# A change to a kernel

A Trainium2 kernel in Tile for eight cores. Each change is traced through the code before it is run; then its result is given, and at the end why.

## The inputs

From the reference program:

~~~python
D_MODEL = 1024
BATCH = 1
SEQ = 1024
DEPTH = 1
GRID_W = 64
CTX_LEN = 256
HEAD_DIM = 64
N_Q_HEADS = 8
N_KV_HEADS = 2
Q_PER_KV = N_Q_HEADS // N_KV_HEADS
ATTN_WIDTH = N_Q_HEADS * HEAD_DIM
KV_WIDTH = N_KV_HEADS * HEAD_DIM
WINDOW = 128
BLOCK = 128
ROPE_BASE = 10000.0
ROPE_PAIRS = HEAD_DIM // 4
CONV_WIDTH = D_MODEL // 2
CONV_K = 3
PEER_HEADS = 8
PEER_KEY_DIM = 256
PEER_N_KEYS = 128
PEER_N_EXPERTS = PEER_N_KEYS * PEER_N_KEYS
PEER_TOPK = 16
PEER_CHUNK = 128
N_MOD = 6
EPS = 1e-6
NEG_INF = -1e30
PROJ_SIZES = (ATTN_WIDTH, KV_WIDTH, KV_WIDTH, CONV_WIDTH, CONV_WIDTH, CONV_WIDTH, D_MODEL, D_MODEL)
PROJ_WIDTH = sum(PROJ_SIZES)
PROJ_SPLITS = tuple(int(s) for s in np.cumsum(PROJ_SIZES)[:-1])
KV_START = ATTN_WIDTH
KV_END = ATTN_WIDTH + 2 * KV_WIDTH
kernel_name = "hybrid_swa_shortconv_peer_dit_layer"
_drawn_inputs = setup_float32
def setup_float32(seed: int = 0) -> dict:
    key = jax.random.key(0)
    ks = jax.random.split(key, 19)
    def nrm(k, shape, s):
        return jax.random.normal(k, shape, jnp.float32) * s
    return {
        "x": nrm(ks[0], (BATCH, SEQ, D_MODEL), 1.0),
        "c": nrm(ks[1], (BATCH, D_MODEL), 1.0),
        "ctx": nrm(ks[2], (BATCH, CTX_LEN, D_MODEL), 1.0),
        "c_ctx": nrm(ks[3], (D_MODEL,), 1.0),
        "w_mod": nrm(ks[4], (DEPTH, D_MODEL, N_MOD * D_MODEL), D_MODEL ** -0.5),
        "b_mod": nrm(ks[5], (DEPTH, N_MOD * D_MODEL), 0.02),
        "norm1_g": 1.0 + nrm(ks[6], (DEPTH, D_MODEL), 0.02),
        "norm2_g": 1.0 + nrm(ks[7], (DEPTH, D_MODEL), 0.02),
        "w_in": nrm(ks[8], (DEPTH, D_MODEL, PROJ_WIDTH), D_MODEL ** -0.5),
        "attn_sink": nrm(ks[9], (DEPTH, N_Q_HEADS), 1.0),
        "conv_w": nrm(ks[10], (DEPTH, CONV_K, CONV_WIDTH), CONV_K ** -0.5),
        "w_attn_out": nrm(ks[11], (DEPTH, ATTN_WIDTH, D_MODEL), ATTN_WIDTH ** -0.5),
        "w_conv_out": nrm(ks[12], (DEPTH, CONV_WIDTH, D_MODEL), CONV_WIDTH ** -0.5),
        "w_mix_out": nrm(ks[13], (DEPTH, D_MODEL, D_MODEL), D_MODEL ** -0.5),
        "peer_w_q": nrm(ks[14], (DEPTH, D_MODEL, PEER_HEADS * PEER_KEY_DIM), D_MODEL ** -0.5),
        "peer_sub_keys": nrm(ks[15], (DEPTH, PEER_HEADS, 2, PEER_N_KEYS, PEER_KEY_DIM // 2),
                             (PEER_KEY_DIM // 2) ** -0.5),
        "peer_u": nrm(ks[16], (DEPTH, PEER_N_EXPERTS, D_MODEL), D_MODEL ** -0.5),
        "peer_v": nrm(ks[17], (DEPTH, PEER_N_EXPERTS, D_MODEL), 0.5),
        "final_g": 1.0 + nrm(ks[18], (D_MODEL,), 0.02),
    }
def setup_float32(seed=0):
    import zlib
    import numpy as np
    out = dict(_drawn_inputs(seed))
    spreads = {}
    factors = {'attn_sink': 8.0, 'final_g': 2.917}
    for name, (base, spread) in spreads.items():
        noise = np.random.default_rng([zlib.crc32(name.encode()), seed]).standard_normal(out[name].shape)
        drawn = base * np.exp(spread * noise) if base else spread * noise
        out[name] = jnp.asarray(drawn.astype(out[name].dtype))
    for name, factor in factors.items():
        out[name] = (out[name] * factor).astype(out[name].dtype)
    return out
def setup_inputs():
    return {k: jnp.asarray(v).astype(jnp.bfloat16) for k, v in setup_float32(0).items()}
~~~

## The kernel

This version passes the check below. Parts that the changes do not touch are left out, as marked.

~~~python
import numpy as np
import ml_dtypes
import concourse.bass as bass
from concourse import mybir
F32 = mybir.dt.float32
BF = mybir.dt.bfloat16
I32 = mybir.dt.int32
U32 = mybir.dt.uint32
ALU = mybir.AluOpType
ACT = mybir.ActivationFunctionType
AX = mybir.AxisListType
RG = [list(range(8))]
NEG = -1.0e30
def input_shard_spec():
    A = ("core_a", "core_b", "hbm")
    return {
        "w_mod": (None, None, A),
        "peer_v": (None, A, None),
    }
def _tables():
    pos = np.arange(-128, 1152)
    row = np.floor_divide(pos, 64).astype(np.float32)
# ... lines 23 to 26 left out
    for p in range(128):
        d = p % 64
        base = row if d < 32 else col
        dd = d % 32
        ang = base * inv[dd % 16]
        cos[p] = np.cos(ang)
        sin[p] = np.sin(ang) * (-1.0 if dd < 16 else 1.0)
    tab = np.zeros((8, 128, 384 * 3 + 2), np.float32)
    a = np.arange(128)
# ... lines 36 to 52 left out
def kernel(tc, ins, outs):
    nc = tc.nc
    pid = nc.sync.partition_id()
    V, S, G, T = nc.vector, nc.scalar, nc.gpsimd, nc.tensor
# ... lines 57 to 60 left out
    def coll(dst, src, **kw):
        with tc.collective(replica_groups=RG, shared_outs=[dst], sems=1) as cc:
            (r,) = cc.sems
            inc = cc.remote_dma_broadcast_einops(dst, src, remote_sem=r, **kw)
            last["wait"] = cc.wait_inc(r, inc, acquire=[dst])
    x_d, w_in = ins["x"][0], ins["w_in"][0]
    with tc.sbuf_pool(name="P0", bufs=1) as P0:
        cst = P0.tile([128, 384], BF, name="cst")
        idf = P0.tile([128, 256], F32, name="idf")
        G.memset(idf[:, 128:256], 1.0)
        ident, perm, ones = cst[:, 0:128], cst[:, 128:256], cst[:, 256:384]
        vT = P0.tile([128, 92], F32, name="vT")
        modC = P0.tile([128, 48], F32, name="modC")
        a2 = P0.tile([128, 8], F32, name="a2")
        x2T = P0.tile([128, 8, 128], F32, name="x2T")
        h2o = P0.tile([128, 8, 128], BF, name="h2o")
        nhalf = P0.tile([128, 8], F32, name="nhalf")
        iox = P0.tile([128, 128, 16], BF, name="iox")
        ioi = P0.tile([128, 512], I32, name="ioi")
# ... lines 80 to 82 left out
        wqkv_xb = P0.tile([128, 16384], BF, tag="T1", name="wqkv_xb")
# ... lines 84 to 86 left out
        wc_wqp = P0.tile([128, 16384], BF, tag="wqv", name="wc_wqp")
        wc = [wc_wqp[:, 4096 * i:4096 * i + 4096].rearrange("p (k c) -> p k c", k=8) for i in range(3)]
        wqp = wc_wqp[:, 12288:16384].rearrange("p (k r g d) -> p k r g d", k=8, r=4, g=2)
        t14 = [P0.tile([128, 512], F32, tag=f"ur{i}", name=f"t{i}") for i in range(4)]
        ld = nc.sync.dma_start
        sl_ = nc.scalar.dma_start
        with tc.sbuf_pool(name="S1", bufs=1) as S1, tc.psum_pool(name="PS1", bufs=2) as PS1:
            def bk(name, tag, shape=(128, 512), dt=F32):
                return PS1.tile(list(shape), dt, tag=tag, bufs=1 if tag in ("tr", "op") else 2, name=name)
            hT = S1.tile([128, 8, 640], BF, name="hT")
            wao = S1.tile([128, 4, 1024], BF, name="wao")
            wco = S1.tile([128, 4, 1024], BF, name="wco")
            wga = S1.tile([128, 8, 1024], BF, name="wga")
            wgv = S1.tile([128, 8, 1024], BF, name="wgv")
            wm = S1.tile([128, 8, 768], BF, tag="mix", name="wm")
            xn = S1.tile([128, 5, 1024], BF, tag="xn", name="xn")
            tab = S1.tile([128, 1154], BF, name="tab")
            vecs = S1.tile([128, 128], BF, name="vecs")
            sinkb = S1.tile([128, 8], BF, name="sinkb")
            cvec = S1.tile([16, 128], BF, name="cvec")
            order = tc.manual_schedule(engines={mybir.EngineType.SP, mybir.EngineType.PE, mybir.EngineType.DVE,
                                                mybir.EngineType.Activation})
            order.__enter__()
            ld(out=cvec[0:8, :], in_=ins["c"][0].rearrange("(a b) -> a b", b=128))
            sl_(out=cvec[8:16, :], in_=ins["c_ctx"][:].rearrange("(a b) -> a b", b=128))
# ... lines 112 to 127 left out
            ss = S1.tile([128, 5], F32, name="ss")
            var = S1.tile([128, 5], F32, name="var")
            rst = S1.tile([128, 5], F32, name="rst")
            junk = S1.tile([128, 1024], BF, tag="junk", name="junk")
            junk2 = S1.tile([128, 1024], BF, tag="junk2", name="junk2")
            col = {1: 0, 0: 1, 2: 2, 3: 3, 4: 4}
            def square(b, on_act):
                if on_act:
                    S.activation(junk[:], xb[:, b, :], ACT.Square, accum_out=ss[:, col[b]:col[b] + 1])
                else:
                    V.tensor_tensor_reduce(out=junk2[:], in0=xb[:, b, :], in1=xb[:, b, :], scale=1.0, scalar=0.0,
                                           op0=ALU.mult, op1=ALU.add, accum_out=ss[:, col[b]:col[b] + 1])
            def rstd(b0, b1):
                V.tensor_scalar(var[:, b0:b1], ss[:, b0:b1], 1.0 / 1024, 1e-6, op0=ALU.mult, op1=ALU.add)
                G.tensor_tensor(rst[:, b0:b1], var[:, b0:b1], nhalf[:, b0:b1], op=ALU.pow)
            tpc = bk("tpc", "p", (128, 16), BF)
            T.transpose(tpc[:], cvec[:], ident[0:16, 0:16])
            cT_ = S1.tile([128, 16], F32, name="cT_")
            V.tensor_copy(cT_[:], tpc[:])
            th = S1.tile([128, 16], F32, name="th")
            S.activation(th[:], cT_[:], ACT.Tanh, scale=0.5)
            sf = S1.tile([128, 16], F32, name="sf")
            V.scalar_tensor_tensor(sf[:], th[:], 1.0, cT_[:], op0=ALU.add, op1=ALU.mult)
            V.tensor_copy(idf[:, 0:128], ident)
            sil = S1.tile([128, 2, 8], BF, name="sil")
            V.tensor_scalar(sil[:].rearrange("p a b -> p (a b)"), sf[:], 0.5, None, op0=ALU.mult)
            def normed(b):
                V.tensor_scalar(xn[:, b, :], xb[:, b, :], rst[:, col[b]:col[b] + 1], None, op0=ALU.mult)
            def tblock(b, tag):
                tp = bk(f"tp{b}", tag, (128, 8, 128), BF)
                for k in range(8):
                    T.transpose(tp[:, k, :], xn[:, b, 128 * k:128 * k + 128], ident)
                return tp
            pm = bk("pm", "op", (128, 12))
            def mods(m0, m1):
                for m in range(m0, m1):
                    for k in range(8):
                        T.matmul(pm[:, 2 * m:2 * m + 2], wm[:, k, 128 * m:128 * m + 128], sil[:, :, k],
                                 start=(k == 0), stop=(k == 7))
            xTr = S1.tile([128, 8, 128], BF, name="xTr")
# ... lines 168 to 183 left out
            ms = S1.tile([128, 12], F32, name="ms")
            V.tensor_copy(ms[:], pm[:])
            mr = S1.tile([128, 8, 12], F32, name="mr")
# ... lines 187 to 200 left out
            wmix = S1.tile([128, 8, 1024], BF, tag="mix", name="wmix")
# ... lines 202 to 214 left out
            modX = S1.tile([128, 16], F32, name="modX")
            V.tensor_tensor(modX[:], mrv[:, 0:16, 1], vT[:, 0:16], op=ALU.add)
            a1 = S1.tile([128, 8], F32, name="a1")
            a1x = S1.tile([128, 8], F32, name="a1x")
            g1h = S1.tile([128, 8], F32, name="g1h")
# ... lines 220 to 236 left out
            Vg = S1.tile([128, 5, 128], BF, name="Vg")
            def vproj(b):
                for k in range(8):
                    T.matmul(vp[b // 3][:, b % 3, :], hT[:, k, 128 * b:128 * b + 128], wqkv[:, k, 640:768],
                             start=(k == 0), stop=(k == 7))
            KT = S1.tile([128, 640], BF, name="KT")
            qT = S1.tile([128, 512], BF, name="qT")
            kb = S1.tile([128, 384], BF, name="kb")
            qb = S1.tile([128, 512], BF, name="qb")
# ... lines 246 to 263 left out
            for k in range(8):
                if k % 2:
                    S.activation(hT[:, k, 384:640], xnT[:, k, 384:640], ACT.Identity,
                                 scale=a1x[:, k:k + 1], bias=modX[:, k:k + 1])
                else:
                    V.tensor_scalar(hT[:, k, 384:640], xnT[:, k, 384:640], a1x[:, k:k + 1], modX[:, k:k + 1],
                                    op0=ALU.mult, op1=ALU.add)
# ... lines 271 to 281 left out
            V.tensor_scalar(g1h[:], modC[:, 16:24], 0.5, None, op0=ALU.mult)
            order.__exit__(None, None, None)
            for k in range(8):
                T.matmul(kc, wqkv[:, k, 512:640], hT[:, k, 384:640], start=(k == 0), stop=(k == 7))
# ... lines 286 to 289 left out
            z = S1.tile([128, 4, 130], F32, name="z")
            cv = S1.tile([128, 4, 128], F32, name="cv")
            cT = S1.tile([128, 4, 128], BF, name="cT")
            tgs, cvb = {}, {}
            def conv_in(c2, j):
                def run():
# ... lines 296 to 301 left out
                    if j == 1:
                        gcs = cvb["g"] = S1.tile([128, 2, 130], F32, tag="gcs", name=f"gcs{c2}")
                        S.copy(gcs[:], pt[:, :, 0:130])
                    else:
# ... lines 306 to 309 left out
                        for c in (2 * c2, 2 * c2 + 1):
                            CE = V
# ... lines 312 to 317 left out
            def conv_b(c2):
                def run():
                    pb = bk(f"pb{c2}", "p", (128, 2, 128))
                    for e in range(2):
                        c = 2 * c2 + e
                        for k in range(8):
                            T.matmul(pb[:, e, :], wc[0][:, k, 128 * c:128 * c + 128], hT[:, k, 128:256],
                                     start=(k == 0), stop=(k == 7))
                    V.tensor_tensor(cT[:, 2 * c2:2 * c2 + 2], pb[:], cv[:, 2 * c2:2 * c2 + 2], op=ALU.mult)
                return run
            def gate(q, nm):
                def run():
                    w = wga if nm == "a" else wgv
                    pgt = bk(f"pgt{nm}{q}", "p", (128, 2, 128))
                    for e in range(2):
                        c = 2 * q + e
                        for k in range(8):
                            T.matmul(pgt[:, e, :], w[:, k, 128 * c:128 * c + 128], hT[:, k, 128:256],
                                     start=(k == 0), stop=(k == 7))
                    if nm not in tgs:
                        tgs[nm] = S1.tile([128, 8, 128], BF, name=f"tg{nm}")
                    S.activation(tgs[nm][:, 2 * q:2 * q + 2, :], pgt[:], ACT.Tanh, scale=0.5)
# ... lines 340 to 342 left out
            mx = S1.tile([128, 8], F32, name="mx")
            ngm = S1.tile([128, 8], F32, name="ngm")
            acc = S1.tile([128, 8], F32, name="acc")
            es = S1.tile([128, 8], F32, name="es")
            den = S1.tile([128, 8], F32, name="den")
            at = S1.tile([128, 8, 64], BF, name="at")
            sc_, Pt, PTt, opb = {}, {}, {}, {}
            PP = S1.tile([128, 6, 640], BF, tag="xn", name="PP")
            def scores(h):
                g, r = h // 4, h % 4
                sc = sc_[h] = bk(f"sc{h}", "s", (128, 1024))
                ql = qT[64 * g:64 * g + 64, 128 * r:128 * r + 128]
                T.matmul(sc[:, 0:384], ql, KT[64 * g:64 * g + 64, 0:384], start=True, stop=False)
                T.matmul(sc[:, 0:384], ident, tab[:, 768:1152], start=False, stop=True)
                T.matmul(sc[:, 384:512], ql, KT[64 * g:64 * g + 64, 384:512], start=True, stop=True)
                T.matmul(sc[:, 512:640], ql, KT[64 * g:64 * g + 64, 512:640], start=True, stop=True)
                V.tensor_reduce(mx[:, h:h + 1], sc[:, 0:640], axis=AX.X, op=ALU.max)
                V.tensor_scalar(ngm[:, h:h + 1], mx[:, h:h + 1], sinkb[:, h:h + 1], -1.0, op0=ALU.max, op1=ALU.mult)
                P = Pt[h] = PP[:, h % 3, :]
                S.activation(P, sc[:, 0:640], ACT.Exp, bias=ngm[:, h:h + 1], accum_out=acc[:, h:h + 1])
            def probsT(h):
                tr = bk(f"tr{h}", "tr", (128, 5, 128), BF)
                for kt in range(5):
                    T.transpose(tr[:, kt, :], Pt[h][:, 128 * kt:128 * kt + 128], ident)
                PT = PTt[h] = PP[:, 3 + h % 3, :].rearrange("p (a b) -> p a b", a=5)
                if h % 2:
                    S.copy(PT, tr[:])
                else:
                    V.tensor_copy(PT, tr[:])
            def pv(h):
# ... lines 373 to 396 left out
            def branch(q, nm):
                w, src, tt = (wao, atT, tgs["a"]) if nm == "a" else (wco, cT, tgs["v"])
                py = bk(f"py{nm}{q}", "p", (128, 4, 128))
                for e in range(4):
                    c = 4 * q + e
                    for k in range(4):
                        T.matmul(py[:, e, :], w[:, k, 128 * c:128 * c + 128], src[:, k, :],
                                 start=(k == 0), stop=(k == 3))
                t5 = t14[(nm == "v") * 2 + q][:]
                V.scalar_tensor_tensor(t5, tt[:, 4 * q:4 * q + 4].rearrange("p a t -> p (a t)"), 1.0,
                                       py[:].rearrange("p a t -> p (a t)"), op0=ALU.add, op1=ALU.mult)
                tms[nm, q] = t5
            mg = S1.tile([128, 8, 128], BF, name="mg")
            def merge(q):
                V.tensor_tensor(mg[:, 4 * q:4 * q + 4, :].rearrange("p a t -> p (a t)"), tms["a", q], tms["v", q],
                                op=ALU.add)
# ... lines 413 to 418 left out
            atT = S1.tile([128, 4, 128], BF, name="atT")
# ... lines 420 to 428 left out
            UT = P0.tile([128, 16, 8, 128], BF, tag="T1", name="UT")
            wq = P0.tile([128, 8, 2048], BF, tag="wqv", name="wq")
# ... lines 431 to 434 left out
            def load_u(i):
                if i < 8:
                    u = UT[:, i].rearrange("p k d -> p (k d)")
                else:
                    u = P0.tile([128, 1024], BF, tag=f"ur{i % 4}", name=f"ur{i}")[:]
                    if i < 12:
                        V.tensor_copy(u[0:1, 0:1], h2o[0:1, 7, 0:1])
                ld(out=u, in_=uv[bass.ds(pid, 1), i].rearrange("a p d -> (a p) d"))
                return u
            def load_wq(q):
                ld(out=wq[:, :, 256 * q:256 * q + 256], in_=wqv[:, :, 256 * q:256 * q + 256])
# ... lines 446 to 448 left out
            for q in range(5):
                load_wq(q)
            tail = tc.manual_schedule(engines={mybir.EngineType.PE, mybir.EngineType.DVE,
                                               mybir.EngineType.Activation})
            tail.__enter__()
            branch(1, "v")
            merge(1)
            tus = {}
            def turn_u(i):
                if i % 2 == 0:
                    tus[i] = bk(f"tus{i}", "s", (128, 2, 8, 128), BF)
                for k in range(8):
                    T.transpose(tus[i - i % 2][:, i % 2, k, :], us[i][:, 128 * k:128 * k + 128], ident)
            def put_u(i):
                S.copy(UT[:, i], tus[i - i % 2][:, i % 2])
# ... lines 464 to 467 left out
            sq = S1.tile([128, 8, 128], BF, tag="junk", name="sq")
# ... lines 469 to 488 left out
            var2 = S1.tile([128, 1], F32, name="var2")
            rs2 = S1.tile([128, 1], F32, name="rs2")
# ... lines 491 to 494 left out
            dg = S1.tile([128, 128], F32, name="dg")
# ... lines 496 to 500 left out
            h2n = S1.tile([128, 8, 128], BF, tag="junk2", name="h2n")
# ... lines 502 to 504 left out
            for c in range(8):
                if c in (0, 1, 2):
                    S.activation(h2o[:, c, :], h2n[:, c, :], ACT.Identity, scale=a2[:, c:c + 1],
                                 bias=modC[:, 24 + c:25 + c])
                else:
                    V.tensor_scalar(h2o[:, c, :], h2n[:, c, :], a2[:, c:c + 1], modC[:, 24 + c:25 + c],
                                    op0=ALU.mult, op1=ALU.add)
# ... lines 512 to 516 left out
        with tc.sbuf_pool(name="S2", bufs=1, reuse_waits="tile") as S2, \
                tc.psum_pool(name="PS", bufs=8, reuse_waits="tile") as PS:
            order = tc.manual_schedule(engines={mybir.EngineType.PE})
            order.__enter__()
            def bank(name, shape=(128, 512), dt=F32):
                return PS.tile(list(shape), dt, tag="p", name=name)
            h2a = S2.tile([128, 8, 8, 128], BF, tag="h2a", name="h2a")
            qhT = S2.tile([128, 16, 128], BF, name="qhT")
            SC = S2.tile([128, 16, 128], F32, tag="sc", name="SC")
            AWh = S2.tile([128, 2, 8, 16, 32], BF, name="AWh")
            AW2 = S2.tile([128, 8, 16, 32], BF, name="AW2")
            Gr = [S2.tile([128, 8, 512], BF, name=f"Gr{i}") for i in range(2)]
            Gs = [S2.tile([128, 128, 32], BF, tag=f"Gs{i}", name=f"Gs{i}") for i in range(2)]
# ... lines 530 to 533 left out
            def trans_u(i, u):
                tu = bank(f"tu{i}", (128, 8, 128), BF)
                for k in range(8):
                    T.transpose(tu[:, k, :], u[:, 128 * k:128 * k + 128], ident)
                S.copy(UT[:, i], tu[:])
            pqs = {}
            def query(q, e0=0, e1=4):
                if e0 == 0:
                    pqs[q] = bank(f"pq{q}", (128, 4, 128))
                pq = pqs[q]
                for e in range(e0, e1):
                    c = 4 * q + e
                    for k in range(8):
                        T.matmul(pq[:, e, :], wq[:, k, 128 * c:128 * c + 128], h2o[:, k, :],
                                 start=(k == 0), stop=(k == 7))
                if e1 == 4:
                    S.copy(qhT[:, 4 * q:4 * q + 4, :], pq[:])
            def score(q):
                psc = bank(f"psc{q}", (128, 512))
                for e in range(4):
                    c = 4 * q + e
                    T.matmul(psc[:, 128 * e:128 * e + 128], qhT[:, c, :], keysT[:, c, :], start=True, stop=True)
                V.scalar_tensor_tensor(SC[:, 4 * q:4 * q + 4, :].rearrange("p a b -> p (a b)").bitcast(I32),
                                       psc[:].bitcast(I32), -128, ioi[:], op0=ALU.bitwise_and, op1=ALU.bitwise_or)
            query(0)
            query(1)
            query(2, 0, 2)
            def topk_all(kx):
                v16 = S2.tile([128, 16, 16], F32, name="v16")
                cand = S2.tile([128, 8, 50], F32, name="cand")
                idb = S2.tile([128, 8, 50], I32, name="idb")
                i1 = S2.tile([128, 8, 16], I32, name="i1")
                j2 = S2.tile([128, 8, 16], I32, name="j2")
                best = S2.tile([128, 8, 16], F32, name="best")
                for c in range(16):
                    V.max(out=v16[:, c, 0:8], in_=SC[:, c, :])
                    V.match_replace(out=SC[:, c, :], in_to_replace=v16[:, c, 0:8], in_values=SC[:, c, :],
                                    imm_value=-3e38)
                    V.max(out=v16[:, c, 8:16], in_=SC[:, c, :])
                v16v = v16[:].rearrange("p (h two) a -> p h two a", two=2)
                v1, v2 = v16v[:, :, 0, :], v16v[:, :, 1, :]
                v16i = v16[:].bitcast(I32).rearrange("p (h two) a -> p h two a", two=2)
                V.tensor_scalar(i1[:], v16i[:, :, 0, :], 127, 7, op0=ALU.bitwise_and, op1=ALU.logical_shift_left)
                V.tensor_scalar(j2[:], v16i[:, :, 1, :], 127, None, op0=ALU.bitwise_and)
                off = 0
                for (a0, na, nb) in ((0, 1, 16), (1, 1, 8), (2, 1, 5), (3, 1, 4), (4, 1, 3), (5, 3, 2), (8, 8, 1)):
                    n = na * nb
                    def pair(dst, s1, s2, op):
                        if na == 1:
                            V.tensor_tensor(dst[:, :, off:off + n], s1[:, :, a0:a0 + 1].to_broadcast([128, 8, nb]),
                                            s2[:, :, 0:nb], op=op)
                        elif nb == 1:
                            V.tensor_tensor(dst[:, :, off:off + n], s1[:, :, a0:a0 + na],
                                            s2[:, :, 0:1].to_broadcast([128, 8, na]), op=op)
                        else:
                            V.tensor_tensor(dst[:, :, off:off + n].rearrange("p h (a b) -> p h a b", a=na),
                                            s1[:, :, a0:a0 + na, None].to_broadcast([128, 8, na, nb]),
                                            s2[:, :, None, 0:nb].to_broadcast([128, 8, na, nb]), op=op)
                    pair(cand, v1, v2, ALU.add)
                    pair(idb, i1, j2, ALU.bitwise_or)
                    off += n
                cI = cand[:].rearrange("p h a -> p (h a)").bitcast(I32)
                V.tensor_scalar_add_int(cI, cI, 0x2000)
                V.scalar_tensor_tensor(cI, cI, -16384, idb[:].rearrange("p h a -> p (h a)"),
                                       op0=ALU.bitwise_and, op1=ALU.bitwise_or)
                for h in range(8):
                    V.max(out=best[:, h, 0:8], in_=cand[:, h, :])
                    V.match_replace(out=cand[:, h, :], in_to_replace=best[:, h, 0:8], in_values=cand[:, h, :],
                                    imm_value=-3e38)
                    V.max(out=best[:, h, 8:16], in_=cand[:, h, :])
                bI = best[:].bitcast(I32).rearrange("p h a -> p (h a)")
                bx = S2.tile([128, 4, 128], I32, name="bx")
                V.tensor_scalar(bx[:, 0, :], bI, 0x3800, 11, op0=ALU.bitwise_and, op1=ALU.logical_shift_right)
                V.tensor_scalar(bx[:, 1, :], bI, 0x780, 7, op0=ALU.bitwise_and, op1=ALU.logical_shift_right)
                V.tensor_scalar(bx[:, 2, :], bI, 127, None, op0=ALU.bitwise_and)
                V.tensor_scalar(bx[:, 3, :], bI, -16384, None, op0=ALU.bitwise_and)
                V.tensor_copy(kx[:, 0:3, :], bx[:, 0:3, :])
                bv = bx[:, 3, :].bitcast(F32).rearrange("p (h a) -> p h a", h=8)
                V.tensor_scalar(eidx[:], bI, 0x3FFF, None, op0=ALU.bitwise_and)
                ex = S2.tile([128, 8, 16], F32, name="ex")
                V.tensor_tensor(ex[:], bv, bv[:, :, 0:1].to_broadcast([128, 8, 16]), op=ALU.subtract)
                S.activation(ex[:], ex[:], ACT.Exp)
                sm = S2.tile([128, 8], F32, name="sm")
                V.tensor_reduce(sm[:], ex[:], axis=AX.X, op=ALU.add)
                V.reciprocal(sm[:], sm[:])
                V.tensor_tensor(kx[:, 3, :].rearrange("p (h a) -> p h a", h=8), ex[:],
                                sm[:, :, None].to_broadcast([128, 8, 16]), op=ALU.mult)
            kx = S2.tile([128, 4, 128], BF, name="kx")
            eidx = S2.tile([128, 128], I32, name="eidx")
            IX = S2.tile([128, 32], U32, name="IX")
            aP = S2.tile([128, 32], F32, name="aP")
            aQ = S2.tile([128, 128], F32, name="aQ")
            hr = S2.tile([128, 8, 4, 32], BF, tag="hr", name="hr")
            hrep = S2.tile([128, 1024], BF, name="hrep")
            ge = S2.tile([128, 3, 1024], BF, name="ge")
            kT = S2.tile([128, 4, 128], BF, name="kT")
            RR = S2.tile([128, 2, 128, 16], BF, tag="sc", name="RR")
            R = [RR[:, i] for i in range(2)]
            L = [S2.tile([128, 8, 16, 16], BF, tag=f"kl{i}", name=f"L{i}") for i in range(2)]
            A8 = S2.tile([128, 8, 16], BF, name="A8")
            B16 = S2.tile([128, 16, 16], BF, name="B16")
            def keys_T():
                pk = bank("pk", (128, 4, 128), BF)
                for e in range(4):
                    T.transpose(pk[:, e, :], kx[:, e, :], ident)
                V.tensor_copy(kT[:], pk[:])
            def onehot(qt, u2):
                b = u2
                t0 = 32 * qt + 16 * u2
                def kc_(e, n):
                    return kT[:, e, None, t0:t0 + 16].to_broadcast([128, n, 16])
                V.tensor_tensor(A8[:], iox[:, 0:8, :], kc_(0, 8), op=ALU.is_equal)
                V.tensor_tensor(A8[:], A8[:], kc_(3, 8), op=ALU.mult)
                V.tensor_tensor(B16[:], iox[:, 0:16, :], kc_(1, 16), op=ALU.is_equal)
                V.tensor_tensor(L[b][:], A8[:, :, None, :].to_broadcast([128, 8, 16, 16]),
                                B16[:, None, :, :].to_broadcast([128, 8, 16, 16]), op=ALU.mult)
                V.tensor_tensor(R[b], iox[:], kc_(2, 128), op=ALU.is_equal)
            def gmat(qt, u2):
                b = u2
                Lv = L[b][:].rearrange("p a b t -> p (a b) t")
                for f in range(4):
                    pG = bank(f"pG{qt}{u2}{f}", (128, 4, 128))
                    for e in range(4):
                        t = 4 * f + e
                        T.matmul(pG[:, e, :], R[b][:, :, t], Lv[:, :, t], start=True, stop=True)
                    c0 = 16 * u2 + 4 * f
                    S.copy(Gs[qt % 2][:, :, c0:c0 + 4], pG[:].rearrange("p t i -> p i t"))
                if u2 == 1:
                    coll(Gr[qt % 2][:], Gs[qt % 2][:].rearrange("p (s i) t -> p s (i t)", s=8),
                         rearrange="R P S F -> S P R F")
            def gate_w(qt):
                dst = AWh[:, qt] if qt < 2 else AW2[:]
                dst = dst.rearrange("p r i t -> p (r i t)")
                src = Gr[qt % 2][:].rearrange("p r f -> p (r f)")
                for e in range(2):
                    V.tensor_tensor(dst[:, 2048 * e:2048 * e + 2048], dst[:, 2048 * e:2048 * e + 2048],
                                    src[:, 2048 * e:2048 * e + 2048], op=ALU.mult)
            def act(g, i):
                if g == 0:
                    pa = bank(f"pa0_{i}", (128, 2, 8, 32))
                    rhs = [h2a[:, :, k, 0:64].rearrange("p r (q t) -> p q r t", q=2) for k in range(8)]
                    dst = AWh[:, :, :, i, :].rearrange("p q r t -> p (q r) t")
                    src = pa[:].rearrange("p q r t -> p (q r) t")
                else:
                    pa = bank(f"pa2_{i}", (128, 8, 32))
                    rhs = [h2a[:, :, k, 64:96] for k in range(8)]
                    dst, src = AW2[:, :, i, :], pa[:]
                for k in range(8):
                    T.matmul(pa[:], UT[:, i, k, :], rhs[k], start=(k == 0), stop=(k == 7))
                S.activation(dst, src, ACT.Gelu)
            def gather_setup():
                for s4 in range(4):
                    V.tensor_copy(IX[32 * s4:32 * s4 + 32, :].bitcast(I32), eidx[96:128, 32 * s4:32 * s4 + 32])
            def h2_rows():
                V.tensor_copy(hr[:], h2o[:, :, None, 96:128].to_broadcast([128, 8, 4, 32]))
                ph = bank("ph", (128, 8, 128), BF)
                for k in range(8):
                    T.transpose(ph[:, k, :], hr[:, k].rearrange("p a t -> p (a t)"), ident)
                V.tensor_copy(hrep[:], ph[:].rearrange("p k d -> p (k d)"))
            gbs = {}
            def gather(j):
                if j < 3:
                    gb = ge[:, j, :]
                elif j < 7:
                    gb = P0.tile([128, 1024], BF, tag=f"ur{j - 3}", name=f"ge{j}")[:]
                else:
                    gb = UT[:, (j - 7) % 16].rearrange("p k d -> p (k d)")
                gbs[j] = gb
                gi = G.indirect_dma_start(gb, None, ins["peer_u"][0],
                                          bass.IndirectOffsetOnAxis(IX[:, j:j + 1], 0))
                if j >= 7:
                    tc.add_manual_dep(gi.ins, last["g1"].ins.name,
                                      mybir.DependencyInfo(mybir.DependencyClass.NoSync,
                                                           mybir.DependencyReason.DATA),
                                      reason="gathers behind the weight exchange")
            def dot(j):
                gb = gbs[j]
                if j % 2 == 0:
                    V.tensor_tensor_reduce(out=gb, in0=gb, in1=hrep[:], scale=1.0, scalar=0.0,
                                           op0=ALU.mult, op1=ALU.add, accum_out=aP[:, j:j + 1])
                else:
                    V.tensor_tensor(gb, gb, hrep[:], op=ALU.mult)
                    S.activation(gb, gb, ACT.Copy, accum_out=aP[:, j:j + 1])
            def gather_end():
                S.activation(aP[:], aP[:], ACT.Gelu)
                for s4 in range(4):
                    V.tensor_copy(aQ[96:128, 32 * s4:32 * s4 + 32], aP[32 * s4:32 * s4 + 32, :])
                V.tensor_tensor(kx[96:128, 3, :], kx[96:128, 3, :], aQ[96:128, :], op=ALU.mult)
            def gather_T():
                pk3 = bank("pk3", (128, 32), BF)
                T.transpose(pk3[:], kx[96:128, 3, :], ident[96:128, 96:128])
                V.tensor_copy(kT[:, 3, 96:128], pk3[:])
            h2_rows()
            us += [load_u(i) for i in range(8, 12)]
            def tu_next(i):
                if i < 16:
                    trans_u(i, us[i])
                    if i + 4 < 16:
                        us.append(load_u(i + 4))
            for i in range(3):
                act(0, i)
            query(2, 2, 4)
            score(0)
            score(1)
            query(3)
            score(2)
            score(3)
            topk_all(kx)
            gather_setup()
            for j in range(3):
                gather(j)
            for i in range(3, 16):
                act(0, i)
                if i < 7:
                    tu_next(i + 5)
                elif i % 2:
                    tu_next(12 + (i - 7) // 2)
                if i == 12:
                    keys_T()
                    onehot(0, 0)
                    onehot(0, 1)
            vt = P0.tile([128, 16, 1024], BF, tag="wqv", name="vt")
            vv = ins["peer_v"][0].rearrange("(i p) d -> p i d", p=128)
            for q in range(8):
                ld(out=vt[:, 2 * q:2 * q + 2, :], in_=vv[:, 2 * q:2 * q + 2, :])
            order.__exit__(None, None, None)
            order = tc.manual_schedule(engines={mybir.EngineType.PE, mybir.EngineType.DVE})
            order.__enter__()
            marks = {0: 0, 2: 1, 5: 2, 8: 3, 11: 4, 13: 5}
            for i in range(16):
                act(2, i)
                if i in marks:
                    n = marks[i]
                    if n >= 2:
                        gather(n + 1)
                    gmat(n // 2, n % 2)
                    if n < 4:
                        onehot((n + 2) // 2, n % 2)
                    if n in (2, 3):
                        gate_w(n - 2)
                    if n == 3:
                        last["g1"] = last["wait"]
                if i >= 9:
                    gather(i - 2)
            for j in range(14):
                dot(j)
            gate_w(2)
            Os = [P0.tile([128, 1024], BF, tag=f"ur{i}", name=f"Os{i}") for i in range(4)]
            OrT = S2.tile([128, 4, 1024], BF, tag="Gs0", name="OrT")
            Or = [OrT[:, i] for i in range(4)]
            outv = outs[0][0].rearrange("(r t) d -> t r d", r=8)
            def var_group(o, nt, parts):
                p3 = bank(f"p3{o}", (nt, 1))
                for c in range(8):
                    T.matmul(p3[:], parts["sq"][:, c, :], ones[:, 0:1], start=(c == 0), stop=(c == 7))
                r3 = parts["r3"] = S2.tile([64, 2], F32, tag="r3", name=f"r3{o}")
                V.tensor_scalar(r3[0:nt, 0:1], p3[:], 1.0 / 1024, 1e-6, op0=ALU.mult, op1=ALU.add)
                G.tensor_tensor(r3[0:nt, 1:2], r3[0:nt, 0:1], nhalf[0:nt, 0:1], op=ALU.pow)
            def finish_group(o, nt, parts):
                r3 = parts["r3"]
                ob = S2.tile([64, 1024], BF, tag="ob", name=f"ob{o}")
                S.activation(ob[0:nt, 0:512], parts["tf0"][:], ACT.Copy, scale=r3[0:nt, 1:2])
                V.tensor_scalar(ob[0:nt, 512:1024], parts["tf1"][:], r3[0:nt, 1:2], None, op0=ALU.mult)
                orr = S2.tile([64, 8, 1024], BF, tag="h2a", name=f"orr{o}")
                coll(orr[0:nt], ob[0:nt, :], repeat="R p f -> S p R f")
                ld(out=outv[o:o + nt], in_=orr[0:nt])
            def summed(o, nt, dp, parts):
                orv = Or[dp][:, 0:16 * nt].rearrange("p (r e t) -> p r e t", r=8, e=2)
                if o == 96 and dp == 3:
                    pr = bank(f"pr{o}_{dp}", (128, 2, nt))
                    for r in range(8):
                        T.matmul(pr[:], ident, orv[:, r], start=(r == 0), stop=(r == 7))
                else:
                    pr = S2.tile([128, 2, nt], F32, tag=f"pr{o}{dp % 2}", name=f"pr{o}_{dp}")
                    V.tensor_reduce(pr[:], orv.rearrange("p r e t -> p e t r"), axis=AX.X, op=ALU.add)
                xv = x2T[:, 2 * dp:2 * dp + 2, o:o + nt]
                V.tensor_tensor(xv, xv, pr[:], op=ALU.add)
                V.tensor_tensor(parts["sq"][:, 2 * dp:2 * dp + 2, :], xv, xv, op=ALU.mult)
                for e in range(2):
                    c = 2 * dp + e
                    V.tensor_scalar(x2T[:, c, o:o + nt], x2T[:, c, o:o + nt], vT[:, 76 + c:77 + c], None, op0=ALU.mult)
            def turned(o, nt, dp, parts):
                if dp % 2 == 0:
                    parts[f"tf{dp // 2}"] = bank(f"tf{o}{dp}", (nt, 512))
                tf = parts[f"tf{dp // 2}"]
                for e in range(2):
                    c = 2 * dp + e
                    T.transpose(tf[:, 128 * (c % 4):128 * (c % 4) + 128], x2T[:, c, o:o + nt], idf[:, 0:128])
            grv = Gr[1][:].rearrange("p r (i t) -> p r i t", i=16)
            size = {0: 64, 64: 32, 96: 32}
            parts = {o: {"sq": S2.tile([128, 8, nt], BF, tag=f"sq3{o}", name=f"sq3{o}")} for o, nt in size.items()}
            def vmul(o, dc):
                nt = size[o]
                osv = Os[dc // 2][:, 0:16 * nt].rearrange("p (r e t) -> p r e t", r=8, e=2)[:, :, dc % 2, :]
                if o == 0:
                    po = bank(f"po{o}_{dc}", (128, 16, 32))[:]
                    rhs = [AWh[:, :, :, i, :].rearrange("p q r t -> p (q r) t") for i in range(16)]
                    dst = osv.rearrange("p r (q t) -> p q r t", q=2)
                    src = po.rearrange("p (q r) t -> p q r t", q=2)
                else:
                    po = bank(f"po{o}_{dc}", (128, 8, 32))[:]
                    rhs = [(AW2[:, :, i, :] if o == 64 else grv[:, :, i, :]) for i in range(16)]
                    dst, src = osv, po
                for i in range(16):
                    T.matmul(po, vt[:, i, 128 * dc:128 * dc + 128], rhs[i], start=(i == 0), stop=(i == 15))
                if (o, dc) == (96, 7):
                    V.tensor_scalar(dst, src, modC[:, 40 + dc:41 + dc], None, op0=ALU.mult)
                else:
                    S.activation(dst, src, ACT.Copy, scale=modC[:, 40 + dc:41 + dc])
            def send(o, dp):
                n = 16 * size[o]
                coll(Or[dp][:, 0:n].rearrange("p (r f) -> p r f", r=8),
                     Os[dp][:, 0:n].rearrange("p (r f) -> p r f", r=8), rearrange="R P S F -> S P R F")
            def pair(o, dp):
                vmul(o, 2 * dp)
                vmul(o, 2 * dp + 1)
            def sum_(o, dp):
                summed(o, size[o], dp, parts[o])
            def turn(o, dps):
                for dp in dps:
                    turned(o, size[o], dp, parts[o])
            def var_(o):
                var_group(o, size[o], parts[o])
            def finish(o):
                finish_group(o, size[o], parts[o])
            nj = 14
            for dp in range(4):
                for e in range(2):
                    vmul(0, 2 * dp + e)
                    for j in range(nj, min(32, nj + 4)):
                        gather(j)
                        dot(j)
                    nj += 4
                    if (dp, e) == (2, 1):
                        gather_end()
                    if (dp, e) == (3, 1):
                        gather_T()
                        onehot(3, 0)
                        onehot(3, 1)
                send(0, dp)
                if dp >= 2:
                    sum_(0, dp - 2)
            order.__exit__(None, None, None)
            with tc.manual_schedule():
                sum_(0, 2)
                pair(64, 0)
                send(64, 0)
                gmat(3, 0)
                sum_(0, 3)
                pair(64, 1)
                turn(0, range(4))
                var_(0)
                send(64, 1)
                gmat(3, 1)
                finish(0)
                sum_(64, 0)
                pair(64, 2)
                send(64, 2)
                sum_(64, 1)
                pair(64, 3)
                send(64, 3)
                sum_(64, 2)
                pair(96, 0)
                send(96, 0)
                sum_(64, 3)
                pair(96, 1)
                turn(64, range(4))
                var_(64)
                send(96, 1)
                finish(64)
                sum_(96, 0)
                pair(96, 2)
                send(96, 2)
                sum_(96, 1)
                vmul(96, 6)
                sum_(96, 2)
                vmul(96, 7)
                send(96, 3)
                turn(96, range(3))
                sum_(96, 3)
                turn(96, [3])
                var_(96)
                finish(96)
~~~

## The check

Each version is built for the chip and then run in the instruction-level simulator with its race detector on. The run must end, and the outputs must be finite and agree with the reference within bounds. A version can fail by a data race, a semaphore race, a deadlock, NaN or inf, wrong values, a read of memory that it has not written, or a refusal by the build. The simulator fills memory that was never written with NaN and refuses most reads of bytes that still belong to an earlier tile. Tile gives a tile its slot at its first write; tiles of one tag take their slots in the order in which the code first writes them, while other ready work may be reordered; a deadlock over slots is found when the kernel is built.

## Change 1, to the kernel above

~~~diff
--- before.py
+++ after.py
@@ -748,7 +748,7 @@
                     tu_next(i + 5)
                 elif i % 2:
                     tu_next(12 + (i - 7) // 2)
-                if i == 12:
+                if i == 11:
                     keys_T()
                     onehot(0, 0)
                     onehot(0, 1)
@@ -757,9 +757,10 @@
             for q in range(8):
                 ld(out=vt[:, 2 * q:2 * q + 2, :], in_=vv[:, 2 * q:2 * q + 2, :])
             order.__exit__(None, None, None)
-            order = tc.manual_schedule(engines={mybir.EngineType.PE, mybir.EngineType.DVE})
+            order = tc.manual_schedule(engines={mybir.EngineType.PE, mybir.EngineType.DVE,
+                                                mybir.EngineType.Activation})
             order.__enter__()
-            marks = {0: 0, 2: 1, 5: 2, 8: 3, 11: 4, 13: 5}
+            marks = {0: 0, 1: 1, 4: 2, 6: 3, 9: 4, 12: 5}
             for i in range(16):
                 act(2, i)
                 if i in marks:
@@ -775,9 +776,6 @@
                         last["g1"] = last["wait"]
                 if i >= 9:
                     gather(i - 2)
-            for j in range(14):
-                dot(j)
-            gate_w(2)
             Os = [P0.tile([128, 1024], BF, tag=f"ur{i}", name=f"Os{i}") for i in range(4)]
             OrT = S2.tile([128, 4, 1024], BF, tag="Gs0", name="OrT")
             Or = [OrT[:, i] for i in range(4)]
@@ -856,14 +854,20 @@
                 var_group(o, size[o], parts[o])
             def finish(o):
                 finish_group(o, size[o], parts[o])
-            nj = 14
+            for j in range(7):
+                dot(j)
+            nj = 7
             for dp in range(4):
                 for e in range(2):
                     vmul(0, 2 * dp + e)
-                    for j in range(nj, min(32, nj + 4)):
-                        gather(j)
+                    n = 5
+                    for j in range(nj, min(32, nj + n)):
+                        if j >= 14:
+                            gather(j)
                         dot(j)
-                    nj += 4
+                    nj += n
+                    if (dp, e) == (1, 1):
+                        gate_w(2)
                     if (dp, e) == (2, 1):
                         gather_end()
                     if (dp, e) == (3, 1):
~~~

### Trace

1. The hunks in order.
 - Hunk 1: `keys_T()`, `onehot(0, 0)`, `onehot(0, 1)` move from trip 12 to trip 11 of the `act(0, i)` loop. They touch bank tag "p", kT, A8, B16, L and RR (tag "sc").
 - Hunk 2: Activation joins PE and DVE in the second manual schedule of the `S2` block. `marks` becomes `{0: 0, 1: 1, 4: 2, 6: 3, 9: 4, 12: 5}`, which moves the gmat, onehot, gate_w and gather(3..6) calls.
 - Hunk 3: `dot(0..13)` and `gate_w(2)` are removed before the Os tiles.
 - Hunk 4: `dot(0..6)` now precede the vmul loop. Each trip takes five dots, a gather is issued only for j >= 14, and `gate_w(2)` comes after trip (1,1).

2. Hunk 1: does anything read at trip 11 before it is written? kx comes from `topk_all(kx)`, coded before the `range(3, 16)` loop. `pk` is a new tile of tag "p", first written by PE in code order after tu_next(14). RR takes the slot of SC. The last SC accesses are the `V.max`/`V.match_replace` calls in topk_all, earlier in code. PE waits for topk at pk. Topk needs score(0..3), which precede it on PE, so no cycle forms. This closes on the code position of `topk_all(kx)`.

3. Hunk 2, marks by hand.
 - i=0: gmat(0,0), onehot(1,0).
 - i=1: gmat(0,1) with the exchange into Gr[0], then onehot(1,1).
 - i=4: gather(3), gmat(1,0), onehot(2,0), gate_w(0).
 - i=6: gather(4), gmat(1,1) with the exchange into Gr[1], onehot(2,1), gate_w(1), g1 set.
 - i=9: gather(5), gmat(2,0), gather(7).
 - i=12: gather(6), gmat(2,1) with the exchange into Gr[0], gather(10).
 - i=15: gather(13).
 Each n from 0 to 5 appears once and in order.

4. Is `last["g1"]` set before its first use? Gathers with j >= 7 begin at i=9, and g1 is set at i=6. The key exists. It still names the wait of exchange 1, because no later coll ran before `if n == 3`.

5. Are L, R, Gs and Gr overwritten too early? onehot(1,0) rewrites L[0] and R[0] after gmat(0,0) in code. onehot(2,0) follows gmat(1,0). Gs[0] is rewritten by gmat(2,0) at i=9, after the i=1 exchange that reads it. Gr[0] receives a second time at i=12, after gate_w(0) at i=4. Those are access edges on named tiles that Tile sees, and the exchange names `shared_outs=[dst]`. Three trips between marks instead of two alter distance only, not direction.

6. Is gate_w(0) multiplying complete data? AWh[:, 0] is written by act(0, 0..15), all before this loop, and Gr[0] is acquired by `acquire=[dst]`. The same holds for qt=1.

7. Can Activation in program order lock with PE and DVE? Take the middle trip i=4. PE runs act(2,4), then gmat(1,0) in four banks. Activation runs the Gelu and then four Gs copies. DVE runs onehot(2,0), then gate_w(0). Every wait points at an instruction coded earlier: gmat at onehot(1,0), each copy at its matmuls, gate_w(0) at the i=1 exchange. Banks of tag "p" are first written in PE order. Each is read by an Activation or DVE instruction coded before the eighth next bank, so a slot wait points backwards too.

8. Gathers into ur: gather(3..6) write tags ur0..ur3. The previous tenants ur12..ur15 are read by trans_u(12..15), at trips 7, 9, 11 and 13 of the earlier loop. Gathers 7..13 write UT[:, 0..6] at i=9..15, after act(2, 0..6). These close.

9. Hunk 3: Os takes ur0..ur3 while the gathered tiles 3..6 are still unread at the `P0.tile(...)` call. Does the early call steal the slot? The slot passes at the first write, which is the activation in vmul(0,0) for Os[0], coded after `for j in range(7): dot(j)`. dot(3) reads ur0, dot(4) ur1, dot(5) ur2 and dot(6) ur3. DVE and Activation are both ordered, and the last ur3 reader, dot(6) on DVE, is coded before vmul(0,6). Had the count been 6, ge6 would be read after Os[0] began, though not after Os[3]. With 7 all four are read first.

10. Hunk 4, trips with real numbers.
 - (0,0): dots 7..11, no gather.
 - (0,1): dots 12, 13, then gather and dot 14, 15, 16.
 - (1,0): 17..21.
 - (1,1): 22..26.
 - (2,0): 27..31.
 - (2,1): nj=32, an empty range, then gather_end.
 So 0..31 are each dotted once. Gathers 0..2 are issued before act(0,3), 3..6 at marks, 7..13 at i>=9 and 14..31 here. None is missing or doubled.

11. Is a UT slot refilled before its dot? Gather(23) targets UT[:, 0], held by gather 7, whose dot is in trip (0,0). Gather(23) comes in trip (1,1). The last, gather(31), targets UT[:, 8], held by 15, dotted in trip (0,1). Odd dots end in `S.activation(gb, gb, ACT.Copy, ...)`, an access that Tile tracks, so the gather on the unordered Pool queue waits for it.

12. gather_end reads all of aP. Its 32 columns are written by dots 0..31, finished in code at (2,0). It closes there.

13. gate_w(2) late: who reads AW2 before it? vmul(0, ...) reads AWh only. AW2 is first read in vmul(64, 0) of pair(64, 0), after the whole loop. Gr[0] has no later receiver, since gmat(3,1) fills Gr[1], whose reader gate_w(1) is at i=6.

14. send(0,0) now precedes gate_w(2). OrT sits in the slot of Gs0, whose last reader is the gmat(2,1) exchange, not gate_w(2). gate_w(2) reads Gr[0], a different tile, so the slot hand-over does not hang on it.

15. Could gate_w(2) close a cycle through Pool? It waits for exchange 2. Later gathers 27..31 need dots 11..15, all before gate_w(2) on DVE. So even gathers moved forward on Pool do not wait on gate_w(2), nor on any send. No loop appears. How exchange instructions are placed among the queues is the builder's, and the Trainium skill does not say.

16. Operands are unchanged in kind: dots and gate_w use SBUF on DVE and Activation, and gathers use the Pool queue, which the Trainium skill's DMA page names for indirect DMAs. The new `n = 5` clashes with nothing: send has its own n, and marks are finished. No tile is added or enlarged.

17. Weighing: no fault was found. The riskiest new access is the first write of Os into ur0..ur3 while gathered rows wait there, closed by `for j in range(7): dot(j)` before the first vmul. Next is the late `gate_w(2)`, closed by the first AW2 read in `pair(64, 0)`. What remains is scheduler behaviour for unordered Pool work around exchanges. The forecast is a pass.

Verdict before the run: it passes the check (chance of passing: 88 in 100).

### Result

The version passed the check.

## Why change 1 passed

A near version deadlocked:

~~~text
concourse.bass_interp.DeadlockException: Deadlock detected!
Tile Os0_2240 (needed by I-2265, InstActivation from kernel.py::840) is waiting for a slot of tag 'ur0' of pool 'P0' (bufs=1); all of that tag's slots are held by ge3_1975.
If the tiles on a line above must be live at the same time, raise bufs= for their tag or give some of them another tag.
Core 0, ins I-2268, InstActivation from kernel.py::716 deadlocked waiting for instruction I-2265, InstActivation from kernel.py::840 to start in instruction I-2268
Core 0, ins I-2271, InstActivation from kernel.py::716 deadlocked waiting for instruction I-2268, InstActivation from kernel.py::716 to start in instruction I-2271
[cut]
~~~

From that version to this one:

~~~diff
--- before.py
+++ after.py
@@ -855,9 +855,11 @@
             def finish(o):
                 finish_group(o, size[o], parts[o])
-            nj = 0
+            for j in range(7):
+                dot(j)
+            nj = 7
             for dp in range(4):
                 for e in range(2):
                     vmul(0, 2 * dp + e)
-                    n = 7 if nj == 0 else 5
+                    n = 5
                     for j in range(nj, min(32, nj + n)):
                         if j >= 14:
~~~

The tightest place is the slot hand-over on `ur0`. Gather 3 fills `tag=f"ur{j - 3}"`, so ge3 holds ur0, and Os[0] needs the same slot (bufs=1). Os[0] is first written by the Activation `S.activation(dst, src, ACT.Copy, ...)` in `vmul(0, 0)`.

In the near version `nj = 0` put dots 0..6 after that `vmul(0, 0)`. The odd dot(3) reads ge3 and ends in an Activation `ACT.Copy`. Activation follows code order in this schedule, so the Os0 write (I-2265) waits for ge3's release, and ge3's last reader stands behind it. The message says this: Os0_2240 waits for the slot held by ge3_1975, I-2268 waits for I-2265 and I-2271 for I-2268. Those two are likely the copies of dot(1) and dot(3); the message does not name the dots.

Here `for j in range(7): dot(j)` precedes the first vmul, so all readers of ge3 to ge6 come before Os[0]. By the code, dots 0..3 are the part needed for Os[0]: Os[1] begins at vmul(0, 2), after two trips of dots (a shorter prologue was not run).

The deciding rule comes from the stated Tile slot rule and the message: the slot passes at the first write, once the old tile's accesses are done, and an ordered engine cannot step past a blocked write. The near version gave no program for a chip.

The trace in hindsight. The forecast was right. Step 9 decided it: it placed the first write of Os[0] in vmul(0,0), paired dots 3..6 with ur0..ur3 and found them coded earlier. Step 5 is false in "Three trips between marks instead of two": the gaps go from 2, 3, 3, 3, 2 to 1, 3, 2, 3, 3, so only the last grows that way; its conclusion stands. Step 1's "Each trip takes five dots" holds only for the first five of the eight trips; the last three take none, and step 10 counts the dots rightly. The near message confirms step 9's suspicion. Step 15 left the builder's placement of exchange instructions open, and no fault came from it in this run.

To carry over. When a tile reuses a slot still holding gathered rows, and the reading engine runs in code order, check that every last reader of the old tile is coded before the new tile's first write on that engine.
